# Later scheduling of the second gate's ada blocks (10 and 11) and of the next layer's early ada sums, with a new weight-load order, accumulators and PSUM bank

A Trainium2 kernel in raw Bass, reviewed for correctness before it was run.

## The reference

~~~python
import math
import jax, jax.numpy as jnp
from jax import lax
import numpy as np
D_MODEL = 1024
BATCH = 1
SEQ = 256
DEPTH = 2
HY_WIDTH = 768
HY_EMB = 33
HY_FFN = 64
HY_FAST_DECAY_PCT = 0.3
HY_SLOW_DECAY_PCT = 1.5
HY_TARGET = 1e-2
HEAD_DIM = 64
ATT_GROUPS = ((128, 1), (512, 4), (2048, 16))
HEADS_PER_GROUP = 4
N_HEADS = HEADS_PER_GROUP * len(ATT_GROUPS)
ATT_WIDTH = N_HEADS * HEAD_DIM
ATT_OUT = HEADS_PER_GROUP * HEAD_DIM
ROPE_THETA = 10000.0
N_BRANCHES = 2
IN_SPLITS = (3 * HY_WIDTH, ATT_WIDTH, ATT_WIDTH, ATT_WIDTH, D_MODEL, D_MODEL)
IN_COLS = sum(IN_SPLITS)
N_EXPERTS = 16
N_GROUPS = 4
EXPERTS_PER_GROUP = N_EXPERTS // N_GROUPS
TOP_K = 2
D_EXPERT = 512
NORM_EPS = 1e-6
MASK_VALUE = -1e30
kernel_name = "hybrid_hyena_dilated_attn_grouped_moe_encoder"
def rms_norm(x, g):
    xf = x.astype(jnp.float32)
    y = xf * lax.rsqrt(jnp.mean(xf * xf, axis=-1, keepdims=True) + NORM_EPS)
    return (y * g.astype(jnp.float32)).astype(x.dtype)
def modulate(h, shift, scale):
    return h * (1 + scale[:, None, :]) + shift[:, None, :]
def short_conv(u, w, b):
    L = u.shape[1]
    up = jnp.pad(u, ((0, 0), (1, 1), (0, 0)))
    return up[:, :L] * w[0] + up[:, 1:L + 1] * w[1] + up[:, 2:] * w[2] + b
def hyena_filters(L, w1, b1, w2, b2, w3, b3, w4, freq):
    f32 = jnp.float32
    t = jnp.linspace(0.0, 1.0, L, dtype=f32)[:, None]
    bands = (HY_EMB - 1) // 2
    w = 2.0 * math.pi * jnp.arange(L, dtype=f32)[:, None] / L
    f = jnp.linspace(1e-4, bands - 1, bands, dtype=f32)[None, :]
    z = jnp.concatenate([t, jnp.cos(f * w), -jnp.sin(f * w)], axis=-1)
    fr = freq.astype(f32)
    h = jnp.sin(fr * (z @ w1.astype(f32) + b1.astype(f32)))
    h = jnp.sin(fr * (h @ w2.astype(f32) + b2.astype(f32)))
    h = jnp.sin(fr * (h @ w3.astype(f32) + b3.astype(f32)))
    k = (h @ w4.astype(f32)).reshape(L, 2, HY_WIDTH)
    max_decay = math.log(HY_TARGET) / HY_FAST_DECAY_PCT
    min_decay = math.log(HY_TARGET) / HY_SLOW_DECAY_PCT
    deltas = jnp.linspace(min_decay, max_decay, HY_WIDTH, dtype=f32)
    decay = jnp.exp(-t * jnp.abs(deltas)[None, :])
    k = k * decay[:, None, :]
    return k[:, 0], k[:, 1]
def bidir_long_conv(z, k_fwd, k_bwd):
    L, C = k_fwd.shape
    kern = jnp.concatenate([k_fwd, jnp.zeros((1, C), jnp.float32), k_bwd[:0:-1]], axis=0)
    kf = jnp.fft.rfft(kern, axis=0)
    zf = jnp.fft.rfft(z.astype(jnp.float32), n=2 * L, axis=1)
    y = jnp.fft.irfft(zf * kf[None], n=2 * L, axis=1)[:, :L]
    return y.astype(z.dtype)
def hyena_mixer(u, w_sc, b_sc, w1, b1, w2, b2, w3, b3, w4, freq, hy_bias):
    L = u.shape[1]
    u = short_conv(u, w_sc, b_sc)
    x0, x1, v = jnp.split(u, 3, axis=-1)
    zv = v * x1
    k_fwd, k_bwd = hyena_filters(L, w1, b1, w2, b2, w3, b3, w4, freq)
    y = bidir_long_conv(zv, k_fwd, k_bwd) + zv * hy_bias
    return y * x0
def rope(x, pos):
    half = HEAD_DIM // 2
    inv = ROPE_THETA ** (-jnp.arange(half, dtype=jnp.float32) / half)
    ang = pos.astype(jnp.float32)[:, None] * inv[None, :]
    cos = jnp.cos(ang)[None, :, None, :]
    sin = jnp.sin(ang)[None, :, None, :]
    xf = x.astype(jnp.float32)
    a, b = xf[..., :half], xf[..., half:]
    return jnp.concatenate([a * cos - b * sin, b * cos + a * sin], axis=-1).astype(x.dtype)
def dilated_band_attention(q, k, v, dil, radius):
    B, L, H, Dh = q.shape
    Ls = L // dil
    nb = -(-Ls // radius)
    Lp = nb * radius
    def strided(t):
        return t.reshape(B, Ls, dil, H, Dh).transpose(0, 2, 3, 1, 4)
    pad4 = ((0, 0), (0, 0), (0, 0))
    qs = jnp.pad(strided(q), pad4 + ((0, Lp - Ls), (0, 0))).reshape(B, dil, H, nb, radius, Dh)
    kp = jnp.pad(strided(k), pad4 + ((radius, Lp - Ls + radius), (0, 0))).reshape(B, dil, H, nb + 2, radius, Dh)
    vp = jnp.pad(strided(v), pad4 + ((radius, Lp - Ls + radius), (0, 0))).reshape(B, dil, H, nb + 2, radius, Dh)
    def band(t):
        return jnp.concatenate([t[:, :, :, 0:nb], t[:, :, :, 1:nb + 1], t[:, :, :, 2:nb + 2]], axis=4)
    kb, vb = band(kp), band(vp)
    s = jnp.einsum('bghnqd,bghnkd->bghnqk', qs, kb, preferred_element_type=jnp.float32) * (Dh ** -0.5)
    blk = jnp.arange(nb)[:, None] * radius
    qpos = blk + jnp.arange(radius)[None, :]
    kpos = blk - radius + jnp.arange(3 * radius)[None, :]
    mask = ((jnp.abs(qpos[:, :, None] - kpos[:, None, :]) <= radius)
            & (kpos[:, None, :] >= 0) & (kpos[:, None, :] < Ls))
    s = jnp.where(mask, s, MASK_VALUE)
    m = jnp.max(s, axis=-1, keepdims=True)
    p = jnp.where(mask, jnp.exp(s - m), 0.0)
    den = jnp.maximum(jnp.sum(p, axis=-1, keepdims=True), 1e-30)
    o = jnp.einsum('bghnqk,bghnkd->bghnqd', (p / den).astype(v.dtype), vb)
    lse = (m + jnp.log(den))[..., 0]
    o = o.reshape(B, dil, H, Lp, Dh)[:, :, :, :Ls].transpose(0, 3, 1, 2, 4).reshape(B, L, H, Dh)
    lse = lse.reshape(B, dil, H, Lp)[:, :, :, :Ls].transpose(0, 3, 1, 2).reshape(B, L, H)
    return o, lse
def dilated_attention_mixer(q, k, v):
    B, L = q.shape[:2]
    outs, lses = [], []
    for g, (win, dil) in enumerate(ATT_GROUPS):
        sl = slice(g * HEADS_PER_GROUP, (g + 1) * HEADS_PER_GROUP)
        o, l = dilated_band_attention(q[:, :, sl], k[:, :, sl], v[:, :, sl], dil, win // (2 * dil))
        outs.append(o)
        lses.append(l)
    alpha = jax.nn.softmax(jnp.stack(lses, axis=0), axis=0)
    o = jnp.sum(alpha[..., None].astype(q.dtype) * jnp.stack(outs, axis=0), axis=0)
    return o.reshape(B, L, ATT_OUT)
def grouped_moe(h, router_w, router_bias, w1, w3, w2):
    B, L, D = h.shape
    t = h.reshape(B * L, D)
    scores = jax.nn.sigmoid(jnp.matmul(t, router_w, preferred_element_type=jnp.float32))
    biased = scores + router_bias.astype(jnp.float32)
    grp = biased.reshape(-1, N_GROUPS, EXPERTS_PER_GROUP)
    grp_score = jnp.sum(lax.top_k(grp, TOP_K)[0], axis=-1)
    sel = jnp.argmax(grp_score, axis=-1)
    in_grp = jnp.arange(N_GROUPS)[None, :] == sel[:, None]
    masked = jnp.where(in_grp[:, :, None], grp, MASK_VALUE).reshape(-1, N_EXPERTS)
    _, idx = lax.top_k(masked, TOP_K)
    wts = jnp.take_along_axis(scores, idx, axis=-1)
    wts = wts / jnp.sum(wts, axis=-1, keepdims=True)
    gates = jnp.sum(jax.nn.one_hot(idx, N_EXPERTS, dtype=jnp.float32) * wts[..., None], axis=1)
    gates = gates.astype(t.dtype)
    y = jnp.zeros_like(t)
    for e in range(N_EXPERTS):
        a = jax.nn.silu(t @ w1[e]) * (t @ w3[e])
        y = y + gates[:, e:e + 1] * (a @ w2[e])
    return y.reshape(B, L, D)
def setup_inputs(seed: int = 0) -> dict:
    key = jax.random.key(seed)
    ks = iter(jax.random.split(key, 32))
    def nrm(shape, scale):
        return jax.random.normal(next(ks), shape, jnp.float32) * scale
    D, E, F = D_MODEL, N_EXPERTS, D_EXPERT
    C3 = 3 * HY_WIDTH
    return {
        "x": nrm((BATCH, SEQ, D), 1.0),
        "c": nrm((BATCH, D), 1.0),
        "norm1_g": 1.0 + nrm((DEPTH, D), 0.02),
        "norm2_g": 1.0 + nrm((DEPTH, D), 0.02),
        "w_ada": nrm((DEPTH, D, 6 * D), D ** -0.5),
        "b_ada": nrm((DEPTH, 6 * D), 0.02),
        "w_in": nrm((DEPTH, D, IN_COLS), D ** -0.5),
        "w_sc": nrm((DEPTH, 3, C3), 3 ** -0.5),
        "b_sc": nrm((DEPTH, C3), 0.02),
        "hf_w1": nrm((DEPTH, HY_EMB, HY_FFN), HY_EMB ** -0.5),
        "hf_b1": nrm((DEPTH, HY_FFN), 0.1),
        "hf_w2": nrm((DEPTH, HY_FFN, HY_FFN), HY_FFN ** -0.5),
        "hf_b2": nrm((DEPTH, HY_FFN), 0.1),
        "hf_w3": nrm((DEPTH, HY_FFN, HY_FFN), HY_FFN ** -0.5),
        "hf_b3": nrm((DEPTH, HY_FFN), 0.1),
        "hf_w4": nrm((DEPTH, HY_FFN, 2 * HY_WIDTH), 0.01),
        "hf_freq": 1.0 + nrm((DEPTH, HY_FFN), 0.01),
        "hy_bias": nrm((DEPTH, HY_WIDTH), 0.5),
        "w_br_h": nrm((DEPTH, HY_WIDTH, D), HY_WIDTH ** -0.5),
        "w_br_a": nrm((DEPTH, ATT_OUT, D), ATT_OUT ** -0.5),
        "w_out": nrm((DEPTH, D, D), D ** -0.5),
        "router_w": nrm((D, E), D ** -0.5),
        "router_bias": nrm((E,), 0.01),
        "moe_w1": nrm((DEPTH, E, D, F), D ** -0.5),
        "moe_w3": nrm((DEPTH, E, D, F), D ** -0.5),
        "moe_w2": nrm((DEPTH, E, F, D), F ** -0.5),
        "final_g": 1.0 + nrm((D,), 0.02),
    }
def reference(x, c, norm1_g, norm2_g, w_ada, b_ada, w_in, w_sc, b_sc,
              hf_w1, hf_b1, hf_w2, hf_b2, hf_w3, hf_b3, hf_w4, hf_freq, hy_bias,
              w_br_h, w_br_a, w_out, router_w, router_bias, moe_w1, moe_w3, moe_w2, final_g):
    B, L, D = x.shape
    pos = jnp.arange(L)
    split_idx = [int(v) for v in np.cumsum(IN_SPLITS)[:-1]]
    c_act = jax.nn.silu(c)
    for i in range(DEPTH):
        mod = c_act @ w_ada[i] + b_ada[i]
        sh1, sc1, g1, sh2, sc2, g2 = jnp.split(mod, 6, axis=-1)
        h = modulate(rms_norm(x, norm1_g[i]), sh1, sc1)
        proj = h @ w_in[i]
        u_hy, q, k, v, gate_hy, gate_at = jnp.split(proj, split_idx, axis=-1)
        y_hy = hyena_mixer(u_hy, w_sc[i], b_sc[i], hf_w1[i], hf_b1[i], hf_w2[i], hf_b2[i],
                           hf_w3[i], hf_b3[i], hf_w4[i], hf_freq[i], hy_bias[i])
        q = rope(q.reshape(B, L, N_HEADS, HEAD_DIM), pos)
        k = rope(k.reshape(B, L, N_HEADS, HEAD_DIM), pos)
        v = v.reshape(B, L, N_HEADS, HEAD_DIM)
        y_at = dilated_attention_mixer(q, k, v)
        merged = (jax.nn.sigmoid(gate_hy) * (y_hy @ w_br_h[i])
                  + jax.nn.sigmoid(gate_at) * (y_at @ w_br_a[i]))
        x = x + g1[:, None, :] * (merged @ w_out[i])
        h = modulate(rms_norm(x, norm2_g[i]), sh2, sc2)
        x = x + g2[:, None, :] * grouped_moe(h, router_w, router_bias, moe_w1[i], moe_w3[i], moe_w2[i])
    return rms_norm(x, final_g)
_drawn_inputs = setup_inputs
def setup_inputs(seed=0):
    import zlib
    import numpy as np
    out = dict(_drawn_inputs(seed))
    spreads = {}
    factors = {'hf_freq': 8.0, 'final_g': 2.796}
    for name, (base, spread) in spreads.items():
        noise = np.random.default_rng([zlib.crc32(name.encode()), seed]).standard_normal(out[name].shape)
        drawn = base * np.exp(spread * noise) if base else spread * noise
        out[name] = __import__('jax').numpy.asarray(drawn.astype(out[name].dtype))
    for name, factor in factors.items():
        out[name] = (out[name] * factor).astype(out[name].dtype)
    return out
~~~

## The kernel before

This version passed the check below.

Parts that the change does not touch are left out, as marked.

~~~python
from collections import deque
from contextlib import ExitStack
import numpy as np
import concourse.bass as bass
from concourse import mybir
F32 = mybir.dt.float32
I32 = mybir.dt.int32
ALU = mybir.AluOpType
ACT = mybir.ActivationFunctionType
AX = mybir.AxisListType
P = 128
D = 1024
SEQ = 256
DEPTH = 2
NT = SEQ // P
ND = D // P
HY = 768
NH_CH = HY // P
NSC = 3 * NH_CH
EMB = 33
FFN = 64
HD = 64
HALF = HD // 2
GROUPS = 3
HPG = 4
HEADS = GROUPS * HPG
GW = HPG * HD
RADIUS = 64
DILATION = (1, 4, 16)
CLASSES = DILATION[1]
CLASS = SEQ // CLASSES
KEYS = SEQ + 2 * CLASS
UNITS = NT * HPG
NE = 16
NG = 4
EPG = NE // NG
TOP_K = 2
FE = 512
NF = FE // P
EPS = 1e-6
NEG = -1e30
FIRST = (0, NE - 1)
CAP_FIRST = 64
RANKED = NE - len(FIRST)
PLAN = (((0, 3), (13, 1)), ((1, 3), (12, 1)), ((2, 2), (8, 1), (9, 1)), ((4, 2), (5, 2)),
        ((3, 2), (10, 1), (11, 1)), ((6, 2), (7, 2)))
STEPS = 1 + len(PLAN)
RANKS = [()] + [tuple(r for r, _ in step) for step in PLAN]
TILES = [(0, 0, 1, 1)] + [tuple(e for e, (_, n) in enumerate(step) for _ in range(n)) for step in PLAN]
MOE = [(s, m, e) for s in range(STEPS) for m in range(3) for e in range(max(TILES[s]) + 1)]
TURNS = 2
W = 512
HW2 = HY // 2
TAPS = SEQ + 1
FOLD = P + 1
SCALE = HD ** -0.5
N_ADA = 6 * D // W
IN_A = 9
N_EARLY = 4
FILTER_C = 5
TAPS_STEP, SPECTRA_STEP = 3, 5
EXTRA_LAST = 3
RING = 6
C_ID = 0
C_ONE = C_ID + P
C_CT = C_ONE + P
C_ST = C_CT + NT * P
C_IC = C_ST + NT * P
C_NYQ = C_IC + NT * FOLD
C_IS = C_NYQ + FOLD
C_COS = C_IS + NT * FOLD
C_SIN = C_COS + SEQ
C_MASK = C_SIN + 2 * SEQ
C_TRI = C_MASK + NT * KEYS
C_IOTA = C_TRI + P
C_DESC = C_IOTA + P
C_STEP = C_DESC + NE
C_BASE = C_STEP + STEPS
C_CAP = C_BASE + NE
C_RBASE = C_CAP + NE
C_RCAP = C_RBASE + NE
C_UP = C_RCAP + NE
C_TWO = C_UP + EPG * EPG
C_ONCE = C_TWO + EPG
C_FOLD = C_ONCE + EPG
C_ALL = C_FOLD + NE
R_N1 = 0
R_WSC = R_N1 + ND
R_BSC = R_WSC + 3 * NSC
R_HYB = R_BSC + NSC
R_ALL = R_HYB + NH_CH
INV2PI = float(np.float32(1.0 / (2.0 * np.pi)))
MAGIC = 1.5 * 2.0 ** 23
N_MLP = 6
N_REST = 3
N_SMALL = 5 * DEPTH + 2
TWOPI_HI = 6.28125
TWOPI_LO = float(2.0 * np.pi - 6.28125)
PI_SAFE = 3.1415925
def constants():
# ... lines 101 to 121 left out
    tab[:, C_COS:C_COS + SEQ] = np.tile(np.cos(ang), (P // HALF, 1))
    tab[:, C_SIN:C_SIN + SEQ] = -np.tile(np.sin(ang), (P // HALF, 1))
    tab[:, C_SIN + SEQ:C_SIN + 2 * SEQ] = np.tile(np.sin(ang), (P // HALF, 1))
    row, j = np.arange(P) % CLASS, np.arange(CLASS)
    for t in range(NT):
# ... lines 127 to 130 left out
        tab[:, c + SEQ + CLASS:c + KEYS] = np.where(near, 0, NEG)
    tab[:, C_TRI:C_TRI + P] = np.triu(np.ones((P, P)), 1)
    tab[:, C_ONE:C_ONE + P] = 1.0
    tab[:, C_IOTA:C_IOTA + P] = np.arange(P)
# ... lines 135 to 140 left out
    for s, step in enumerate(PLAN):
        col = (s + 1) * P
        for r, n in step:
            tab[:, C_RBASE + r] = col
            tab[:, C_RCAP + r] = 32 * n
            col += 32 * n
    tab[:, C_UP:C_UP + EPG * EPG] = np.triu(np.ones((EPG, EPG)), 1).reshape(1, -1)
    tab[:, C_TWO:C_TWO + EPG] = TOP_K - 0.5 - np.arange(EPG)
    tab[:, C_ONCE:C_ONCE + EPG] = 0.5 - np.arange(EPG)
# ... lines 150 to 163 left out
def trunk_kernel(nc, t, out):
    with ExitStack() as ctx:
        def sb(name, shape, dt=F32):
            return ctx.enter_context(nc.sbuf_tensor(name, shape, dt))
        def sem(name):
            return ctx.enter_context(nc.semaphore(name))
# ... lines 170 to 184 left out
        KX = hy[:, 4 * HY:5 * HY]
# ... lines 186 to 218 left out
        AREA = 6656
# ... lines 220 to 297 left out
        bank = [ctx.enter_context(nc.psum_tensor(f"bank{i}", [P, 512], F32)) for i in range(8)]
# ... lines 299 to 343 left out
        v_ada = sem("v_ada")
        p_mod = sem("p_mod")
        v_mod = sem("v_mod")
        v_A1 = sem("v_A1")
        v_A2 = sem("v_A2")
# ... lines 349 to 422 left out
        p_half = sem("p_half")
        v_yS = sem("v_yS")
        p_sc = sem("p_sc")
        v_acc = sem("v_acc")
        def spill_sems(tag):
            return {n: sem(f"{n}_{tag}") for n in (
                "x_in", "x_sel", "x_hg", "x_ahg", "x_vhg", "x_up", "x_sil", "x_act", "x_turn", "x_aturn",
                "x_down", "x_yS", "x_sc", "x_acc", "x_sq")}
        spill = [spill_sems(L) for L in range(DEPTH)]
        def head(L):
            yield from (("ada", b) for b in range(N_EARLY) if L == 0)
            for b in range(8):
                yield from (("in", b), ("ada", N_EARLY + b))
            yield "in", 8
            yield "in", IN_A
            if L + 1 < DEPTH:
                yield from (("next", 0), ("in", IN_A + 1), ("next", 1), ("brh", 0), ("next", 2), ("brh", 1), ("next", 3))
            else:
                yield from (("in", IN_A + 1), ("brh", 0), ("brh", 1))
            yield from (("in", IN_A + 2), ("in", IN_A + 3), ("bra", 0), ("out", 0), ("out", 1))
        blocks = [(L,) + key for L in range(DEPTH)
                  for key in (*head(L), *(("moe", key) for key in MOE))]
        plan = {}
        def place_blocks():
            spaces = [r[:, :] for r in ring] + extra
            landings = [[0, 0] for _ in spaces]
            free = deque((r, None) for r in range(RING))
            for key in blocks:
                L, kind, b = key
                if (L, kind) == (DEPTH - 1, "moe") and b == (1, 0, 0):
                    free.extendleft(((RING + 1, None), (RING, None)))
                r, old = free.popleft()
                while r == RING + 1 and b[0] > EXTRA_LAST:
                    r, old = free.popleft()
                halves = []
# ... lines 458 to 467 left out
        for L, kind, b in blocks:
            if kind != "moe":
                loads.append((L, kind, b, None))
            elif b[2] == 0:
                loads += [(L, kind, b[0:2] + (e,), h) for h in range(2) for e in range(max(TILES[b[0]]) + 1)]
        def released(L, kind, b, half):
            if kind == "ada":
                return (p_ada, b + 1) if L == 0 and b < N_EARLY else (v_ada, L * N_ADA + b + 1)
            if kind == "next":
                return v_ada, (L + 1) * N_ADA + b + 1
            if kind == "in":
                if b < 4:
                    return p_u, L * NSC + 4 * b + 4
                if b < 7:
                    return p_qk, L * 6 + 2 * b - 7
                return (p_v, L * 3 + (1, 3)[b - 7]) if b < IN_A else (p_gate, L * 8 + 2 * (b - IN_A) + 2)
            if kind == "brh":
                return p_br, L * 8 + 2 * b + 2
            if kind == "bra":
                return p_br, L * 8 + 8
            if kind == "out":
                return p_wo, L * 4 + 2 * b + 2
            s, m, _ = b
            if half == 0:
                return p_half, (L * STEPS + s) * 3 + m + 1
            return (p_up, (L * STEPS + s) * 2 + 1 + m) if m < 2 else (p_down, (L * STEPS + s + 1) * 2)
        def acc(L, n):
            return acc_main[n % 2] if n >= N_EARLY else (acc_next if L else acc_start)[n % 2]
        def spectra_after(L, c):
            u = 2 * (c - FILTER_C)
            return range(u, u + 2) if L == 0 and c >= FILTER_C and u < 8 else ()
        def taps_after(L, c):
            return range(4 + 2 * c, 6 + 2 * c) if L == 0 and c < 2 else ()
        def nyquist_after(L, c):
            return L == 0 and c == FILTER_C + 4
        def taps_in(L, s, spot):
            return range(4 * spot, 4 * spot + 4) if L + 1 < DEPTH and s == TAPS_STEP else ()
        def spectra_in(L, s, spot):
            return range(4 * spot, 4 * spot + 4) if L + 1 < DEPTH and s == SPECTRA_STEP else ()
        def nyquist_in(L, s):
            return L + 1 < DEPTH and s == SPECTRA_STEP + 1
        def filter_bank(L, n):
            return bank[(5, 4 if L else 7)[n]]
# ... lines 511 to 518 left out
        def _(sp):
# ... lines 520 to 523 left out
            for L, kind, b, half in loads:
                _, _, old, r = plan[L, kind, b]
                dst, landing, _ = slot(L, kind, b, half or 0)
                if old:
                    done, value = released(*old, half)
                    sp.wait_ge(done, value)
                elif half:
                    pass
                elif r == RING:
                    sp.wait_ge(p_br, (L + 1) * 8)
                elif r > RING:
                    sp.wait_ge(v_wo, (L + 1) * 4)
                if kind == "bra":
                    sp.dma_start(dst[:, 0:2 * D].rearrange("p (k f) -> p k f", f=D),
                                 t["w_br_a"][L, :, :].rearrange("(k p) f -> p k f", p=P)).then_inc(landing, 16)
                elif kind == "brh":
                    sp.dma_start(dst[:, 0:NH_CH * W].rearrange("p (k f) -> p k f", f=W),
                                 t["w_br_h"][L, :, b * W:(b + 1) * W].rearrange("(k p) f -> p k f", p=P))\
                      .then_inc(landing, 16)
                elif kind == "moe":
                    s, m, e = b
                    if (m, e, half) == (0, 0, 0):
# ... lines 546 to 554 left out
                else:
                    l = L + (kind == "next")
                    src = {"ada": t["w_ada"], "next": t["w_ada"], "in": t["w_in"], "out": t["w_out"]}[kind]
                    sp.dma_start(dst[:, :].rearrange("p (k f) -> p k f", f=W),
                                 src[l, :, b * W:(b + 1) * W].rearrange("(k p) f -> p k f", p=P)).then_inc(landing, 16)
# ... lines 560 to 611 left out
        def _(pe):
            def mm(dst, lhsT, rhs, start, stop):
                return pe.matmul(dst, lhsT, rhs, start=start, stop=stop, skip_group_check=True)
            for L in range(DEPTH):
                def landed(kind, b):
                    w, landing, value = slot(L, kind, b)
                    pe.wait_ge(landing, value)
                    return w
                def block_of(kind, b):
                    return landed(kind, b)[:, :].rearrange("p (k f) -> p k f", f=W)
                def ada_post(n, l=L):
                    pe.wait_ge(v_ada, l * N_ADA + n + 1)
                    part = acc(l, n)
                    if n // 2 in (2, 5):
                        q = (n // 2 == 5) * 2 + n % 2
                        if q >= 1:
                            pe.wait_ge(v_mod, l * 4 + q)
                        elif l == 0:
                            pe.wait_ge(a_ks, 8)
                        mm(bank[7][:, :], ones, part, True, True).then_inc(p_mod, 1)
                    else:
                        for j in range(4):
                            last = mm(bank[0 if l else 6][:, n * 4 + j:n * 4 + j + 1], part[:, j * P:(j + 1) * P],
                                      ones[:, 0:1], True, True)
                        last.then_inc(p_mod, 1)
                def ada_post_part(n, k):
                    if k == 0:
                        pe.wait_ge(v_ada, L * N_ADA + n + 1)
                    half = slice(n % 2 * 64, n % 2 * 64 + 64)
                    last = mm(bank[6][half, (n // 2) * ND + k:(n // 2) * ND + k + 1], acc(L, n)[:, k::ND],
                              ones[:, 0:1], True, True)
                    if k == ND - 1:
                        last.then_inc(p_mod, 1)
                def ada(n):
                    w = block_of("ada", n)
                    if n >= 1:
                        pe.wait_ge(v_ada, n)
# ... lines 649 to 662 left out
                def taps(u, l):
# ... lines 664 to 667 left out
                    if u >= 2:
                        pe.wait_ge(v_kt, l * 12 + u - 1)
                    first = (0, FOLD)[lt] if b == 0 else (1, P)[lt]
                    mm(filter_bank(l, n)[:, 0:HW2], fh[l * FFN:(l + 1) * FFN, first:first + P],
                       hw4(l, b, n), True, True).then_inc(p_kt, 1)
                def spectrum(u, l):
                    b, m, n = u // 4, u // 2 % 2, u % 2
# ... lines 675 to 679 left out
                    mm(filter_bank(l, n)[:, 0:HW2], (ctab, stab)[b][:, m, :],
                       decays[l][:, b, (m + b) % 2, n * HW2:(n + 1) * HW2], True, True).then_inc(p_ks, 1)
                if L == 0:
                    pe.wait_ge(s_id, 16)
                    pe.wait_ge(s_mlp, 16 * N_MLP)
                    pe.transpose(bank[4][:, 0:4], hrow, ident[0:4, 0:4]).then_inc(p_hv, 1)
                    mm(bank[7][:, 0:TAPS], hw1[:, :, :].rearrange("k l n -> k (l n)"), zpos[0:EMB, :], True, True)\
                        .then_inc(p_fil, 1)
                    pe.wait_ge(s_c, 16)
                    pe.transpose(bank[0][:, 0:ND], crow, ident[0:ND, 0:ND]).then_inc(p_c, 1)
                    pe.wait_ge(s_mlp23, 16 * 2)
                    for s, w in ((1, hw2), (2, hw3)):
                        pe.wait_ge(a_fh, s)
                        settle(pe)
                        for l in range(DEPTH):
                            rows = slice(l * FFN, (l + 1) * FFN)
                            last = mm(bank[7][rows, 0:TAPS], w[rows, :], fh[rows, :], True, True)
                        last.then_inc(p_fil, 1)
                    pe.wait_ge(v_c, 2)
                    pe.wait_ge(v_vec, 1)
                    ada(0)
                    taps(0, 0)
                    taps(1, 0)
                    ada(1)
                    taps(2, 0)
                    taps(3, 0)
# ... lines 706 to 708 left out
                    pe.transpose(bank[6][:, DEPTH * P:DEPTH * P + DEPTH * 6 * ND], brow[:, :],
                                 ident[0:DEPTH * 6 * ND, 0:DEPTH * 6 * ND]).then_inc(p_vec, 1)
                    ada(2)
                    pe.wait_ge(v_vec, 4)
                    ada_post(0)
                    ada_post(1)
                    transposes_to_h()
                    ada_post(2)
                    ada(3)
                    ada_post(3)
                else:
                    transposes_to_h()
                for c in range(NSC):
# ... lines 722 to 724 left out
                    for k in range(ND):
                        if c == 0 and k % 2 == 0:
                            pe.wait_ge(v_hT, L * 4 + k // 2 + 1)
                        last = mm(bank[c % 4][:, 0:SEQ], w[:, k, (c % 4) * P:(c % 4 + 1) * P], hT[:, k, :],
                                  k == 0, k == ND - 1)
                        if c == 16 and k < ND - 1:
                            ada_post_part(6, k)
                    last.then_inc(p_u, 1)
# ... lines 733 to 738 left out
                    if c in (9, 12):
                        ada_post(4 + (c - 9) // 3)
                def project(g, post=None, xx_post=1):
                    col = NSC * P + g * GW
# ... lines 743 to 746 left out
                    for xx in range(2):
                        for k in range(ND):
                            for hh in range(HPG):
                                a = o + hh * HD + xx * HALF
                                last = mm(bank[4 + g % 2][hh * HALF:(hh + 1) * HALF, xx * SEQ:(xx + 1) * SEQ],
                                          w[:, k, a:a + HALF], hT[:, k, :], k == 0, k == ND - 1)
                            if post is not None and xx == xx_post and (xx, k) != (1, ND - 1):
                                ada_post_part(post, k)
                    last.then_inc(p_qk, 1)
                    if post is not None and xx_post:
                        ada_post_part(post, ND - 1)
                def conv_turn():
# ... lines 759 to 767 left out
                def conv_spectrum(u):
# ... lines 769 to 773 left out
                    for s, tab in enumerate((ctab, stab)):
                        last = mm(bank[2 * (u % 2) + s][:, 0:HW2], tab[:, m, :],
                                  ztok[:, (m + s) % 2, n * HW2:(n + 1) * HW2], True, True)
                    last.then_inc(p_z, 1)
                def conv_back(c):
# ... lines 779 to 783 left out
                    even, odd = bank[c % 4][:, 0:FOLD], bank[c % 4][:, FOLD:2 * FOLD]
                    mm(bank[c % 4][:, 0:2 * FOLD], Ks[:, 0, part], istab_both, True, False)
                    mm(even, Kr[:, 0, part], ictab[:, 0, :], False, False)
                    mm(even, Ks[:, 1, part], istab[:, 1, :], False, True)
                    last = mm(odd, Kr[:, 1, part], ictab[:, 1, :], False, True)
                    last.then_inc(p_y, 1)
                pe.wait_ge(v_kx, (L + 1) * 2)
# ... lines 791 to 794 left out
                conv_spectrum(1)
                project(2)
                conv_spectrum(2)
                conv_spectrum(3)
                project(3, 8)
                pe.wait_ge(s_rest, 16 * N_REST)
                for c in range(4):
                    conv_back(c)
                project(4)
                for c in range(4, NH_CH):
                    conv_back(c)
                project(5, 9, 0)
                ada_post(10)
                pe.wait_ge(v_sh, L + 1)
                pe.wait_ge(v_y, (L + 1) * NH_CH)
                mm(bank[1][:, 0:NE], ones, shift_sum, True, True).then_inc(p_sh, 1)
                def near_values():
                    w = block_of("in", 7)
                    for tt in range(NT):
                        for k in range(ND):
                            last = mm(bank[6][:, tt * GW:(tt + 1) * GW], hT[:, k, tt * P:(tt + 1) * P], w[:, k, GW:W],
                                      k == 0, k == ND - 1)
                    last.then_inc(p_v, 1)
                def class_values(pair):
                    w = block_of("in", 8)
# ... lines 820 to 844 left out
                def turn_prob(u):
                    pe.wait_ge(v_p, L * UNITS + u + 1)
                    if u:
                        pe.wait_ge(a_pt, L * UNITS + u)
                    for b in range(KEYS // P):
                        last = pe.transpose(bank[5][:, b * P:(b + 1) * P], prob[:, u, b * P:(b + 1) * P], ident)
                    last.then_inc(p_pt, 1)
                def values(u):
                    tt, hh = u // HPG, u % HPG
                    pe.wait_ge(a_pt, L * UNITS + u + 1)
                    rows, cols = slice(hh % 2 * HD, hh % 2 * HD + HD), slice(hh * HD, (hh + 1) * HD)
                    o = hh // 2 * SEQ + tt * P
                    for kt in range(NT):
                        mm(bank[6][rows, o:o + P], v0[:, kt, cols], pT[:, kt * P:(kt + 1) * P], kt == 0, False)
                    for c in range(2):
                        last = mm(bank[6][rows, o + c * CLASS:o + (c + 1) * CLASS], v12[:, 2 * tt + c, cols],
                                  pT[:, SEQ + c * CLASS:SEQ + (c + 1) * CLASS], False, True)
                    last.then_inc(p_o, 1)
                def gate(q, tt, half):
                    w = block_of("in", IN_A + q)
                    if q >= 1 and half == 0:
                        pe.wait_ge(a_gate, L * 8 + 2 * q + tt - 1)
                    for k in range(4 * half, 4 * half + 4):
                        last = mm(bank[(7, 4)[tt]][:, :], hT[:, k, tt * P:(tt + 1) * P], w[:, k, :],
                                  k == 0, k == ND - 1)
                    if half:
                        last.then_inc(p_gate, 1)
                pe.wait_ge(v_A2, L + 1)
                near_values()
                ada_post(11)
                pe.wait_ge(v_qk, (L + 1) * 6)
                pe.wait_ge(v_shl, L + 1)
                scores(0)
                pe.wait_ge(v_mod, (L + 1) * 4)
                class_values(0)
                scores(1)
                class_values(1)
                pe.wait_ge(a_v, (L + 1) * 3)
                for u in range(UNITS):
                    turn_prob(u)
                    gate(u // 4, u // 2 % 2, u % 2)
                    values(u)
                    if L + 1 < DEPTH and u in (3, 5):
                        ada_post((u - 3) // 2, L + 1)
                def branch(q, w, src, ks, o):
                    for tt in range(NT):
                        if q >= 1:
                            pe.wait_ge(v_br, L * 8 + 2 * q + tt - 1)
                        for k in range(ks):
                            last = mm(bank[2 + tt][:, :], src[:, k, tt * P:(tt + 1) * P], w[:, k, o:o + W],
                                      k == 0, k == ks - 1)
                        last.then_inc(p_br, 1)
                for q in range(2):
                    wv = landed("brh", q)[:, 0:NH_CH * W].rearrange("p (k f) -> p k f", f=W)
                    branch(q, wv, x0T, NH_CH, 0)
                    if L + 1 < DEPTH:
                        ada_post(2 + q, L + 1)
                for q in (2, 3):
                    for tt in range(NT):
                        gate(q, tt, 0)
                        gate(q, tt, 1)
                wv = landed("bra", 0)[:, 0:2 * D].rearrange("p (k f) -> p k f", f=D)
                pe.wait_ge(a_yat, L + 1)
                branch(2, wv, yatT, 2, 0)
                branch(3, wv, yatT, 2, W)
                for k in range(ND):
                    if k % 4 == 0:
                        pe.wait_ge(v_br, L * 8 + 6 + k // 2)
                    for tt in range(NT):
                        last = pe.transpose(bank[(5, 6, 7, 4)[k // 2]][:, (k % 2) * SEQ + tt * P:(k % 2) * SEQ + (tt + 1) * P],
                                            merged[:, tt, k * P:(k + 1) * P], ident)
                    if k % 2:
                        last.then_inc(p_mt, 1)
                if L + 1 < DEPTH:
# ... lines 919 to 939 left out
                for n in range(2):
                    w = block_of("out", n)
                    for tt in range(NT):
                        for k in range(ND):
                            if n == 0 and tt == 0 and k % 2 == 0:
                                pe.wait_ge(a_mt, L * 4 + k // 2 + 1)
                            if n == 1 and tt == 1 and k == ND // 2:
                                turn_x(0)
                            last = mm(bank[2 * n + tt][:, :], mT[:, k, tt * P:(tt + 1) * P], w[:, k, :],
# ... lines 949 to 953 left out
                for tt in range(NT):
                    pe.wait_ge(a_part, L * NT + tt + 1)
                    last = mm(bank[2][:, tt * NE:(tt + 1) * NE], part[:, tt, :], fold, True, True)
                last.then_inc(p_lg, 1)
                pe.wait_ge(v_oh, L + 1)
                mm(bank[5][:, 0:2 * NE], tri, rt[oh], True, False)
                mm(bank[5][:, NE:2 * NE], ones, rb[oh][:, 0, :], False, True).then_inc(p_pos, 1)
                mm(bank[6][:, 0:NE], ones, rb[oh][:, 0, :], True, False)
                mm(bank[6][:, 0:NE], ones, rb[oh][:, 1, :], False, True).then_inc(p_cnt, 1)
                def gather(s):
                    pe.wait_ge(v_sel, L * STEPS + s + 1)
# ... lines 965 to 972 left out
                def up(s, which):
                    n = L * STEPS + s
                    ws = [slot(L, "moe", (s, which, e))[0].rearrange("p (k f) -> p k f", f=FE) for e in range(max(TILES[s]) + 1)]
                    for k in range(ND):
                        if k % (ND // 2) == 0:
                            for e in range(len(ws)):
                                _, landing, value = slot(L, "moe", (s, which, e), k // (ND // 2))
                                pe.wait_ge(landing, value)
                        if which == 0 and k == 0:
                            pe.wait_ge(a_hg, n + 1)
                        if which == 0 and k == 4:
                            pe.wait_ge(v_hg, n + 1)
                        for j in range(4):
# ... lines 986 to 1016 left out
                def scatter(s):
# ... lines 1018 to 1020 left out
                    for tt in range(NT):
                        for h in range(2):
                            if tt == 0:
                                pe.wait_ge(v_yS, n * 2 + h + 1)
                            if n:
                                pe.wait_ge(v_acc, (n - 1) * 4 + k + 1)
                            if L + 1 < DEPTH and k == 2 and s + 1 in (TAPS_STEP, TAPS_STEP + 1):
                                pe.wait_ge(v_kt, (L + 1) * 12 + 4 * (s + 2 - TAPS_STEP))
                            if L + 1 < DEPTH and k == 2 and s + 1 in (SPECTRA_STEP, SPECTRA_STEP + 1):
                                pe.wait_ge(a_ks, (L + 1) * 8 + 4 * (s + 2 - SPECTRA_STEP))
                            k += 1
                            mm(bank[2 + 2 * tt + h][:, :], selT[:, tt * P:(tt + 1) * P],
                               yS[:, h * W:(h + 1) * W], True, True).then_inc(p_sc, 1)
                def next_filter(s, spot):
                    if taps_in(L, s, spot) or spectra_in(L, s, spot):
# ... lines 1036 to 1059 left out
                with pe.If(over > 0):
                    X = spill[L]
# ... lines 1062 to 1104 left out
        def _(sc):
# ... lines 1106 to 1114 left out
            for L in range(DEPTH):
# ... lines 1116 to 1175 left out
                for u in range(UNITS):
                    sc.wait_ge(p_pt, L * UNITS + u + 1)
                    if u:
                        sc.wait_ge(p_o, L * UNITS + u)
                    sc.activation(pT, bank[5][:, 0:KEYS], ACT.Copy).then_inc(a_pt, 1)
                    if u % 2:
                        open_gate(u // 4, u // 2 % 2)
                sc.wait_ge(p_o, (L + 1) * UNITS)
                for c in range(2):
                    last = sc.activation(yatT[:, c, :].rearrange("p (j r) -> p r j", r=CLASSES),
# ... lines 1186 to 1263 left out
                with sc.If(over > 0):
                    X = spill[L]
# ... lines 1266 to 1310 left out
        def _(dv):
# ... lines 1312 to 1324 left out
            for L in range(DEPTH):
                vT = vTs[L]
                def ada_copy(n):
                    dv.wait_ge(p_ada, n + 1)
                    if n >= 2:
                        dv.wait_ge(p_mod, n - 1)
                    dv.tensor_copy(acc(L, n), bank[4][:, :]).then_inc(v_ada, 1)
                def ada_part(n, k, l=L, kind="ada"):
                    w, landing, value = slot(L, kind, n)
                    part, c = acc(l, n), cpad[:, k, 0:1]
                    wk = w[:, k * W:(k + 1) * W]
                    if k == 0:
                        dv.wait_ge(landing, value)
                        if n >= 2:
                            dv.wait_ge(p_mod, l * N_ADA + n - 1)
                        link(dv.tensor_scalar(part, wk, c, None, ALU.mult))
                    elif k < ND - 1:
                        link(dv.scalar_tensor_tensor(part, wk, c, part, ALU.mult, ALU.add))
                    else:
                        dv.scalar_tensor_tensor(part, wk, c, part, ALU.mult, ALU.add).then_inc(v_ada, 1)
                def ada_parts(first, start, stop):
                    for i in range(start, stop):
                        ada_part(first + i // ND, i % ND)
                def ada_gate(n):
                    if n // 2 in (2, 5):
                        g = g1b if n // 2 == 2 else g2b
                        cols = slice((n % 2) * W, (n % 2 + 1) * W)
                        dv.wait_ge(s_gbias, (L + 1) * 32)
                        dv.wait_ge(p_mod, L * N_ADA + n + 1)
                        dv.tensor_tensor(g[:, cols], bank[7][:, :], g[:, cols], ALU.add).then_inc(v_mod, 1)
                def norm():
                    if L:
                        dv.wait_ge(a_chain, L * 4 + 1)
                        dv.tensor_tensor(ss[:, :], ssq[:, 0, :], ssq[:, 1, :], ALU.add).then_inc(v_ss, 1)
                        dv.wait_ge(v_ss, L)
                    dv.wait_ge(a_sq, L * 2 + 1)
                    rsqrt(link)
                    dv.sem_inc(v_rs, 1)
                    return dv.tensor_scalar(xn[:, 0, :], x[:, 0, :], rs[:, 0:1], None, ALU.mult)
                def to_h():
                    for j in range(4):
                        dv.wait_ge(p_tr, L * 8 + j + 1)
# ... lines 1367 to 1380 left out
                def shift_and_scale(l):
                    dv.wait_ge(p_mod, l * N_ADA + N_EARLY)
                    cols = slice(0, 2 * ND)
                    link(dv.tensor_tensor(modT[:, cols], bank[0 if l else 6][:, cols], bT[:, l, cols], ALU.add))
# ... lines 1385 to 1438 left out
                for c in range(NSC):
# ... lines 1440 to 1457 left out
                    for u in taps_after(L, c):
                        decayed(u, L)
                    if L == 0 and c in (2, 3):
                        butterfly(0, c - 2)
                    if c and nyquist_after(L, c - 1):
                        nyquist_row(L)
                    if c >= 2:
                        ada_parts(4, 2 * (c - 2), 2 * (c - 2) + 2)
                    if c in (11, 14):
                        ada_gate(4 + (c - 11) // 3)
                def second_shift_and_scale():
                    dv.wait_ge(p_mod, L * N_ADA + 10)
                    cols = slice(3 * ND, 5 * ND)
                    link(dv.tensor_tensor(modT[:, cols], bank[6][:, cols], b2[:, L, :, :].rearrange("p a k -> p (a k)"),
# ... lines 1472 to 1522 left out
                def softmax(tt):
                    part = slice(tt * HPG, (tt + 1) * HPG)
                    for hh in range(HPG):
                        u = tt * HPG + hh
                        dv.wait_ge(p_s, L * UNITS + u + 1)
                        settle(dv)
                        last = dv.tensor_tensor_reduce(out=prob[:, u, :], in0=bank[hh][:, 0:KEYS], in1=mask[:, tt, :],
                                                       scale=1.0, scalar=-3e38, op0=ALU.add, op1=ALU.max,
                                                       accum_out=stat[:, 0, u:u + 1])
                    link(last)
                    dv.tensor_scalar(stat[:, 2, part], stat[:, 0, part], -SCALE, None, ALU.mult).then_inc(v_s, 1)
                    dv.wait_ge(a_p, L * NT + tt + 1)
                    link(dv.tensor_scalar(stat[:, 1, part], stat[:, 1, part], 1e-30, None, ALU.max))
                    link(dv.reciprocal(stat[:, 3, part], stat[:, 1, part]))
                    for u in range(tt * HPG, (tt + 1) * HPG):
                        dv.tensor_scalar(prob[:, u, :], prob[:, u, :], stat[:, 3, u:u + 1], None, ALU.mult)\
                          .then_inc(v_p, 1)
                dv.wait_ge(v_u, (L + 1) * NSC)
                if L == 0:
                    dv.wait_ge(s_rest, 16 * N_REST)
                rope(0)
                ada_parts(8, 0, 7)
                rope(1)
                conv_product(0)
                conv_product(1)
                ada_parts(8, 7, 11)
                rope(2)
                conv_product(2)
                conv_product(3)
                ada_parts(8, 11, 15)
                rope(3)
                for c in range(4):
                    conv_out(c)
                ada_parts(8, 15, 23)
                rope(4)
                for c in range(4, NH_CH):
                    conv_out(c)
                ada_parts(8, 23, 30)
                second_shift_and_scale()
                rope(5)
                dv.wait_ge(p_sh, L + 1)
                dv.tensor_copy(shift_logit, bank[1][:, 0:NE]).then_inc(v_shl, 1)
                ada_parts(8, 30, 32)
                ada_gate(10)
                ada_gate(11)
                for tt in range(NT):
                    softmax(tt)
                if L + 1 < DEPTH:
                    for n in range(N_EARLY):
                        for k in range(ND):
                            ada_part(n, k, L + 1, "next")
                for q in range(4):
                    if q == 2:
                        if L + 1 < DEPTH:
                            shift_and_scale(L + 1)
                        link(dv.memset(routerA, 0.0))
                        dv.tensor_tensor(routerA[:, :, 0:NE], router[:, :, :],
                                         A2[:, :].unsqueeze(2).to_broadcast([P, ND, NE]), ALU.mult).then_inc(v_ra, 1)
                    for tt in range(NT):
                        dv.wait_ge(a_gate, L * 8 + 2 * q + tt + 1)
                        dv.wait_ge(p_br, L * 8 + 2 * q + tt + 1)
                        cols = slice((q % 2) * W, (q % 2 + 1) * W)
                        if q < 2:
                            dv.tensor_tensor(merged[:, tt, cols], bank[2 + tt][:, :], sg[:, q % 2, tt, :], ALU.mult)\
                              .then_inc(v_br, 1)
                        else:
# ... lines 1589 to 1763 left out
                with dv.If(over > 0):
                    X = spill[L]
# ... lines 1766 to 1804 left out
            L = DEPTH
# ... lines 1806 to 1816 left out
_INS = ["x", "c", "norm1_g", "norm2_g", "w_ada", "b_ada", "w_in", "w_sc", "b_sc", "hf_w1", "hf_b1", "hf_w2", "hf_b2",
        "hf_w3", "hf_b3", "hf_w4", "hf_freq", "hy_bias", "w_br_h", "w_br_a", "w_out", "router_w", "router_bias",
        "moe_w1", "moe_w3", "moe_w2", "final_g"]
def kernel(**inputs):
# ... lines 1821 to 1824 left out
    for name in _INS:
        a = np.ascontiguousarray(inputs[name])
        arrays[f"in_{name}_dram"] = a
        t[name] = nc.dram_tensor(f"in_{name}_dram", a.shape, mybir.dt.from_np(a.dtype), kind="ExternalInput").ap()
    for name, a in zip(("cst", "decay", "zpos"), constants()):
        arrays[f"in_{name}_dram"] = a
        t[name] = nc.dram_tensor(f"in_{name}_dram", a.shape, F32, kind="ExternalInput").ap()
    out = nc.dram_tensor("out_0_dram", (1, SEQ, D), F32, kind="ExternalOutput").ap()
# ... lines 1833 to 1836 left out
~~~

## The change

The change takes the two ada column blocks that form the MoE gate `g2` out of the hyena/rope phase and sums them on the Vector engine after the softmax, since `g2b` is not needed until the MoE. The next layer's four early sums are spread between the branch merges instead of running as one lump. Load order, accumulator choice, PSUM bank and PE post positions move with them, so weight streaming and both engines stay busier.

~~~diff
--- before.py
+++ after.py
@@ -56,8 +56,9 @@
 SCALE = HD ** -0.5
 N_ADA = 6 * D // W
 IN_A = 9
 N_EARLY = 4
+N_LATE = 10
 FILTER_C = 5
 TAPS_STEP, SPECTRA_STEP = 3, 5
 EXTRA_LAST = 3
 RING = 6
@@ -431,16 +432,21 @@
         spill = [spill_sems(L) for L in range(DEPTH)]
         def head(L):
             yield from (("ada", b) for b in range(N_EARLY) if L == 0)
             for b in range(8):
-                yield from (("in", b), ("ada", N_EARLY + b))
-            yield "in", 8
-            yield "in", IN_A
-            if L + 1 < DEPTH:
-                yield from (("next", 0), ("in", IN_A + 1), ("next", 1), ("brh", 0), ("next", 2), ("brh", 1), ("next", 3))
-            else:
-                yield from (("in", IN_A + 1), ("brh", 0), ("brh", 1))
-            yield from (("in", IN_A + 2), ("in", IN_A + 3), ("bra", 0), ("out", 0), ("out", 1))
+                yield "in", b
+                if N_EARLY + b < N_LATE:
+                    yield "ada", N_EARLY + b
+            yield from (("in", 8), ("in", IN_A), ("ada", N_LATE), ("in", IN_A + 1), ("ada", N_LATE + 1))
+            for b in range(2):
+                if L + 1 < DEPTH:
+                    yield "next", b
+                yield "brh", b
+            for b in range(2):
+                if L + 1 < DEPTH:
+                    yield "next", 2 + b
+                yield "in", IN_A + 2 + b
+            yield from (("bra", 0), ("out", 0), ("out", 1))
         blocks = [(L,) + key for L in range(DEPTH)
                   for key in (*head(L), *(("moe", key) for key in MOE))]
         plan = {}
         def place_blocks():
@@ -491,9 +497,11 @@
             if half == 0:
                 return p_half, (L * STEPS + s) * 3 + m + 1
             return (p_up, (L * STEPS + s) * 2 + 1 + m) if m < 2 else (p_down, (L * STEPS + s + 1) * 2)
         def acc(L, n):
-            return acc_main[n % 2] if n >= N_EARLY else (acc_next if L else acc_start)[n % 2]
+            if N_EARLY <= n < N_LATE:
+                return acc_main[n % 2]
+            return (acc_next if L or n >= N_LATE else acc_start)[n % 2]
         def spectra_after(L, c):
             u = 2 * (c - FILTER_C)
             return range(u, u + 2) if L == 0 and c >= FILTER_C and u < 8 else ()
         def taps_after(L, c):
@@ -627,9 +635,9 @@
                         if q >= 1:
                             pe.wait_ge(v_mod, l * 4 + q)
                         elif l == 0:
                             pe.wait_ge(a_ks, 8)
-                        mm(bank[7][:, :], ones, part, True, True).then_inc(p_mod, 1)
+                        mm(bank[7 if n < N_LATE else 1][:, :], ones, part, True, True).then_inc(p_mod, 1)
                     else:
                         for j in range(4):
                             last = mm(bank[0 if l else 6][:, n * 4 + j:n * 4 + j + 1], part[:, j * P:(j + 1) * P],
                                       ones[:, 0:1], True, True)
@@ -803,9 +811,8 @@
                 project(4)
                 for c in range(4, NH_CH):
                     conv_back(c)
                 project(5, 9, 0)
-                ada_post(10)
                 pe.wait_ge(v_sh, L + 1)
                 pe.wait_ge(v_y, (L + 1) * NH_CH)
                 mm(bank[1][:, 0:NE], ones, shift_sum, True, True).then_inc(p_sh, 1)
                 def near_values():
@@ -870,23 +877,21 @@
                     if half:
                         last.then_inc(p_gate, 1)
                 pe.wait_ge(v_A2, L + 1)
                 near_values()
-                ada_post(11)
                 pe.wait_ge(v_qk, (L + 1) * 6)
                 pe.wait_ge(v_shl, L + 1)
                 scores(0)
-                pe.wait_ge(v_mod, (L + 1) * 4)
                 class_values(0)
                 scores(1)
                 class_values(1)
                 pe.wait_ge(a_v, (L + 1) * 3)
                 for u in range(UNITS):
                     turn_prob(u)
                     gate(u // 4, u // 2 % 2, u % 2)
                     values(u)
-                    if L + 1 < DEPTH and u in (3, 5):
-                        ada_post((u - 3) // 2, L + 1)
+                    if u == UNITS - 2:
+                        ada_post(N_LATE)
                 def branch(q, w, src, ks, o):
                     for tt in range(NT):
                         if q >= 1:
                             pe.wait_ge(v_br, L * 8 + 2 * q + tt - 1)
@@ -896,14 +901,18 @@
                         last.then_inc(p_br, 1)
                 for q in range(2):
                     wv = landed("brh", q)[:, 0:NH_CH * W].rearrange("p (k f) -> p k f", f=W)
                     branch(q, wv, x0T, NH_CH, 0)
-                    if L + 1 < DEPTH:
-                        ada_post(2 + q, L + 1)
+                    if q == 0:
+                        ada_post(N_LATE + 1)
+                    elif L + 1 < DEPTH:
+                        ada_post(0, L + 1)
                 for q in (2, 3):
                     for tt in range(NT):
                         gate(q, tt, 0)
                         gate(q, tt, 1)
+                        if L + 1 < DEPTH and q + tt < 4:
+                            ada_post(q + tt - 1 if q == 2 else 3, L + 1)
                 wv = landed("bra", 0)[:, 0:2 * D].rearrange("p (k f) -> p k f", f=D)
                 pe.wait_ge(a_yat, L + 1)
                 branch(2, wv, yatT, 2, 0)
                 branch(3, wv, yatT, 2, W)
@@ -1334,9 +1343,9 @@
                     part, c = acc(l, n), cpad[:, k, 0:1]
                     wk = w[:, k * W:(k + 1) * W]
                     if k == 0:
                         dv.wait_ge(landing, value)
-                        if n >= 2:
+                        if n >= 2 or kind == "next":
                             dv.wait_ge(p_mod, l * N_ADA + n - 1)
                         link(dv.tensor_scalar(part, wk, c, None, ALU.mult))
                     elif k < ND - 1:
                         link(dv.scalar_tensor_tensor(part, wk, c, part, ALU.mult, ALU.add))
@@ -1350,9 +1359,9 @@
                         g = g1b if n // 2 == 2 else g2b
                         cols = slice((n % 2) * W, (n % 2 + 1) * W)
                         dv.wait_ge(s_gbias, (L + 1) * 32)
                         dv.wait_ge(p_mod, L * N_ADA + n + 1)
-                        dv.tensor_tensor(g[:, cols], bank[7][:, :], g[:, cols], ALU.add).then_inc(v_mod, 1)
+                        dv.tensor_tensor(g[:, cols], bank[7 if n < N_LATE else 1][:, :], g[:, cols], ALU.add).then_inc(v_mod, 1)
                 def norm():
                     if L:
                         dv.wait_ge(a_chain, L * 4 + 1)
                         dv.tensor_tensor(ss[:, :], ssq[:, 0, :], ssq[:, 1, :], ALU.add).then_inc(v_ss, 1)
@@ -1540,40 +1549,44 @@
                 dv.wait_ge(v_u, (L + 1) * NSC)
                 if L == 0:
                     dv.wait_ge(s_rest, 16 * N_REST)
                 rope(0)
-                ada_parts(8, 0, 7)
+                ada_parts(8, 0, 4)
                 rope(1)
                 conv_product(0)
                 conv_product(1)
-                ada_parts(8, 7, 11)
+                ada_parts(8, 4, 8)
                 rope(2)
                 conv_product(2)
                 conv_product(3)
-                ada_parts(8, 11, 15)
+                ada_parts(8, 8, 12)
                 rope(3)
                 for c in range(4):
                     conv_out(c)
-                ada_parts(8, 15, 23)
+                ada_parts(8, 12, 16)
                 rope(4)
                 for c in range(4, NH_CH):
                     conv_out(c)
-                ada_parts(8, 23, 30)
                 second_shift_and_scale()
                 rope(5)
                 dv.wait_ge(p_sh, L + 1)
                 dv.tensor_copy(shift_logit, bank[1][:, 0:NE]).then_inc(v_shl, 1)
-                ada_parts(8, 30, 32)
-                ada_gate(10)
-                ada_gate(11)
                 for tt in range(NT):
                     softmax(tt)
-                if L + 1 < DEPTH:
-                    for n in range(N_EARLY):
+                ada_parts(N_LATE, 0, 2 * ND)
+                ada_gate(N_LATE)
+                def next_sums(first, stop):
+                    for n in range(first, stop if L + 1 < DEPTH else first):
                         for k in range(ND):
                             ada_part(n, k, L + 1, "next")
                 for q in range(4):
+                    if q == 0:
+                        ada_gate(N_LATE + 1)
+                        next_sums(0, 1)
+                    if q == 1:
+                        next_sums(1, 2)
                     if q == 2:
+                        next_sums(2, N_EARLY)
                         if L + 1 < DEPTH:
                             shift_and_scale(L + 1)
                         link(dv.memset(routerA, 0.0))
                         dv.tensor_tensor(routerA[:, :, 0:NE], router[:, :, :],
~~~

## The check

The check is the build for the chip, then a run in the instruction-level simulator with its race detector on. The run must end, and the outputs must be finite and agree with the reference within bounds. The ways it can end:

A. it passes
B. a data race: two accesses to the same memory (SBUF, PSUM or DRAM) that nothing orders, a PSUM bank conflict among them
C. a semaphore race: a wait that different increments can meet, or an increment or clear that is not ordered with a wait and can change what the wait sees
D. deadlock or hang: instructions wait on each other for ever, whether the build finds the cycle, the simulator stops, or the run times out
E. NaN or inf turns up in an output or on the way
F. wrong values: finite, but they differ from the reference by more than the check allows
G. a read of memory that was never written or still holds another tile's data, or an access out of bounds
H. the build refuses the kernel: no space, an operand or instruction that the hardware rules do not allow, or a check of the builder such as low-precision accumulation
I. the chip stops the program with an error

## The review, before the run

**Load ring (deadlock).** Layer 0's head still has 34 blocks and layer 1's still 26, so the MoE enters the ring at the same phase. Part of the placement code is not shown; this assumes the six slots rotate first in, first out.

In layer 0 the new order gives these releases:
- `ada10` (20) takes `in5`'s slot (`p_qk` 3), `in10` (21) takes `ada9`'s (`v_ada` 10), and `ada11` (22) takes `in6`'s (`p_qk` 5).
- `next0` takes `in7`'s (`p_v` 1), `brh0` takes `in8`'s (`p_v` 3), `next1` takes `in9`'s (`p_gate` 2), and `brh1` takes `ada10`'s (`v_ada` 11).
- `next2` takes `in10`'s (`p_gate` 4), `in11` takes `ada11`'s (`v_ada` 12), `next3` takes `next0`'s (`v_ada` 13), and `in12` takes `brh0`'s (`p_br` 2).
- `bra` waits `v_ada` 14, `out0` waits `p_br` 4, and `out1` waits `v_ada` 15.

No release needs a block loaded later. Layer 1 holds too: `in12` waits `v_ada` 23 and `out0` waits `v_ada` 24.

**PE against DVE (deadlock).**
- After the softmax, DVE sums 10 and 11. These need only `p_mod` 9 and 10, which PE gave in projections 3 and 5.
- `ada_gate(10)` waits for `p_mod` 11, posted at `u == UNITS - 2`. That post needs `v_ada` 11 and `v_mod` 2, both already reached.
- `ada_gate(11)` waits for the post after `branch(0)`, which has no `v_br` wait.
- `next_sums(0, 1)` gives `v_ada` 13. Merge q=0 releases `branch(1)`, and then `ada_post(0, L + 1)` gives `p_mod` 13.
- Next 2 needs 13. Next 3 needs 14, posted after `gate(2,0)` from `v_ada` 14.
- `shift_and_scale(L + 1)` needs `p_mod` 16, posted after `gate(3,0)`. That gate needs `a_gate` 5, and the `sg` half it refills was released by merge q=0.
- `q + tt - 1 if q == 2 else 3` under `q + tt < 4` yields exactly 1, 2, 3.

The chain closes without a cycle.

**Counts.** `p_mod` still rises in order 0..11 and then 12..15, as does `v_ada`. `v_mod` still rises four per layer, from gates 4, 5, 10 and 11.

**Accumulators.** `acc_next[0]` now serves 10, next 0 and next 2; `acc_next[1]` serves 11, next 1 and next 3. The widened guard `if n >= 2 or kind == "next"` waits for `p_mod` 11, 12, 13 and 14, which in each case is the post that read that buffer last. Layer 1's blocks 10 and 11 wait for 21 and 22, beyond the old readers at 15 and 16.

**Bank 1.** `shift_logit` is copied out before `v_shl`, which PE awaits. The softmax reads bank 1 before DVE raises `v_ada` 11, which `ada_post(10)` awaits. Post 11 waits for `v_mod` `l * 4 + 3`, meaning gate 10 has read the bank. `out` with n=0, tt=1 writes bank 1 after PE has seen `v_br` increments that follow gate 11 on DVE. By the Trainium skill's PSUM page a write may not overlap another engine's access to the same bank and quadrant; each pair here is ordered.

**Bank 7.** The removed `pe.wait_ge(v_mod, (L + 1) * 4)` appears to have kept `class_values` off a bank gate 11 was still reading. The last gate read of bank 7 is now gate 5, at c = 14. PE waits for `v_qk` and `v_shl`, both later on DVE.

**Bank 0.** It collects next-layer columns until `shift_and_scale`. Gates use banks 7 and 4, branches use 2 and 3, and `out` comes after `v_br`.

**Earlier sums.** Blocks 8 and 9 still finish at the same DVE points, ahead of `project(3, 8)` and `project(5, 9, 0)`. Arithmetic, shapes and dtypes are unchanged, and DVE's self-dependences keep their `link`.

**Least trust.** The storage behind `acc_next` is not shown. It now lives in layer 1 as well, and longer in layer 0. The earlier version already wrote it straight after the softmax and read it through both `brh` branches. An alias with `prob`, `sg`, `yatT` or `merged` would therefore already have raced. A `routerA` alias would still be fenced by the `p_mod` waits.

Chances: A 79%, B 8%, C 1%, D 5%, E 1%, F 4%, G 1%, H 1%, I 0%.

Forecast: A

## The result

The version passed the check. It also gave the right result on a Trainium2 chip.

## An earlier try

An earlier version of this change gave wrong values:

~~~text
output 0 (1, 256, 1024): relative error 1.004e+00 (under 2e-2 is asked for); farthest at (0, 25, 883): 15.329071998596191 for -5.245853900909424
~~~

From that version to this one:

~~~diff
--- before.py
+++ after.py
@@ -1354,19 +1354,19 @@
                 def ada_parts(first, start, stop):
                     for i in range(start, stop):
                         ada_part(first + i // ND, i % ND)
                 def ada_gate(n):
                     if n // 2 in (2, 5):
                         g = g1b if n // 2 == 2 else g2b
                         cols = slice((n % 2) * W, (n % 2 + 1) * W)
                         dv.wait_ge(s_gbias, (L + 1) * 32)
                         dv.wait_ge(p_mod, L * N_ADA + n + 1)
-                        dv.tensor_tensor(g[:, cols], bank[7][:, :], g[:, cols], ALU.add).then_inc(v_mod, 1)
+                        dv.tensor_tensor(g[:, cols], bank[7 if n < N_LATE else 1][:, :], g[:, cols], ALU.add).then_inc(v_mod, 1)
                 def norm():
                     if L:
                         dv.wait_ge(a_chain, L * 4 + 1)
                         dv.tensor_tensor(ss[:, :], ssq[:, 0, :], ssq[:, 1, :], ALU.add).then_inc(v_ss, 1)
                         dv.wait_ge(v_ss, L)
                     dv.wait_ge(a_sq, L * 2 + 1)
                     rsqrt(link)
                     dv.sem_inc(v_rs, 1)
                     return dv.tensor_scalar(xn[:, 0, :], x[:, 0, :], rs[:, 0:1], None, ALU.mult)
~~~

## Which parts matter

Each of these was run through the same check:

- the change without its part at lines 631 to 874 (from `mm(bank[7][:, :], ones, part, True, True).then_inc(p_mod, 1)`) of the kernel before: deadlocked ("DeadlockException: Deadlock detected! / simulate(): machine quiescent with 18 timeline(s) still parked — deadlock: /   core 0 I-1091: parked on SemWait { wait: SyncWait { sync_type: semaphore, id: 180, ant_name: Some("p_br"), wait_mode: sem_ge_imm, wait_value: Some(8), wait_reg: None }, receive_overhead_ns: 8 }")
- the change without its part at lines 878 to 901 (from `pe.wait_ge(v_mod, (L + 1) * 4)`) of the kernel before: deadlocked ("DeadlockException: Deadlock detected! / simulate(): machine quiescent with 16 timeline(s) still parked — deadlock: /   core 0 I-1091: parked on SemWait { wait: SyncWait { sync_type: semaphore, id: 180, ant_name: Some("p_br"), wait_mode: sem_ge_imm, wait_value: Some(8), wait_reg: None }, receive_overhead_ns: 8 }")
- the change without its part at lines 906 to 1354 (from `wv = landed("bra", 0)[:, 0:2 * D].rearrange("p (k f) -> p k f", f=D)`) of the kernel before: deadlocked ("DeadlockException: Deadlock detected! / simulate(): machine quiescent with 62 timeline(s) still parked — deadlock: /   core 0 I-1091: parked on SemWait { wait: SyncWait { sync_type: semaphore, id: 180, ant_name: Some("p_br"), wait_mode: sem_ge_imm, wait_value: Some(8), wait_reg: None }, receive_overhead_ns: 8 }")

## Why

**Both sides name the same bank.** PE posts blocks 10 and 11 with `bank[7 if n < N_LATE else 1][:, :]`, and `ada_gate` reads with the same expression. The earlier try differed only in the read, which was `bank[7][:, :]`; its relative error was 1.004. By count, PE's last write to bank 7 before either gate is `gate(1, 0)`, at u = 4 and 5, and its next is `gate(2, 0)`, after `branch(1)`. So `g2b` got gate pre-activations plus bias: finite and wrong. Every semaphore count stayed correct.

**Posts must follow their sums, without holding work the sums need.** Three runs with a part left out all deadlocked. Each quotes an instruction with the same id, I-1091, parked on `p_br` 8, so each stopped before layer 0's eighth branch increment. That waiter is downstream, and its engine cannot be told from the lines printed. The cycles below come from code order.

- *Without 631 to 874.* PE runs `project(5, 9, 0)`, the old `ada_post(10)`, then the matmul that raises `p_sh`. DVE runs `dv.wait_ge(p_sh, L + 1)`, the softmaxes, then `ada_parts(N_LATE, 0, 2 * ND)`. PE waits for `v_ada` 11 before raising `p_sh`; DVE waits for `p_sh` before raising `v_ada` 11.
- *Without 878 to 901.* PE runs `scores(0)`, `pe.wait_ge(v_mod, (L + 1) * 4)`, then `scores(1)`. DVE runs `softmax(0)`, `softmax(1)`, then gates 10 and 11. PE waits for `v_mod` 4 while gates 4 and 5 have given 2; DVE's `softmax(1)` waits for the scores PE has not issued. Even past that, no post of block 10 or 11 remains for `ada_gate` to meet.
- *Without 906 to 1354.* PE runs `ada_post(0, L + 1)`, gates 2 and 3, `branch(2)`, then `branch(3)`. DVE at q = 2 runs `next_sums(2, N_EARLY)` before that merge. Next block 3 waits for `p_mod` 14, but no post follows the thirteenth before `branch(3)`. PE's `branch(3)` waits for `v_br` 5, which that merge would give.

In the full change the chain closes: `p_mod` 11 comes at u = 6, 12 after `branch(0)`, 13 after `branch(1)`, and 14 to 16 in the gate loop.

**Bank 1 reuse.** Softmax reads it before `v_ada` 11, which post 10 awaits. Post 11 waits for `v_mod` 3, which gate 10 raises after reading. `out` writes it after PE has awaited `v_br` 8, later on DVE than gate 11. Dropping the `v_mod` wait would let post 11 overwrite block 10's sums (not run).

**Bank 7 without the removed wait.** The last gate read there is now block 5's, in the c loop. PE awaits `v_qk` and `v_shl`, later on DVE, before `class_values(0)` writes the bank.

**Accumulators.** `acc_next` is shared by 10, 11 and the next sums. For next 2 and 3 the waits are 13 and 14, the posts that last read each buffer. For next 0 and 1 the widened guard asks for 11 and 12, which DVE already awaited in `ada_gate(10)` and `ada_gate(11)`. On the shown order that addition changes nothing; it was not run alone.

**Not settled.** The new load order, the `acc` choice and the DVE schedule were not left out singly. The left-out parts bundle lines: PE's bank choice and the DVE guard were never isolated. The storage of `acc_next` is in lines left out; only the passing runs speak for it.

## On a chip

This version also gave the right result on a Trainium2 chip, so what stays open is other timings than those of that run. The Trainium skill's page "PSUM — Partial Sum Buffer" says that two engines overlapping on one bank and quadrant raise an error and can give wrong data; that the reuse of banks 1 and 7 cannot overlap rests on the waits in the code.

## The review in hindsight

The review forecast A, and A was the result. The deciding step was the walk through `p_mod` 9 to 16 against the DVE order. All three deadlocked runs broke a link in that walk: the early `ada_post(10)`, the restored `v_mod` 4 wait with the lost late posts of 10 and 11, and the lost posts in the gate loop.

It has one real gap. Under "Bank 1" it treats gate 10 as the reader of bank 1, but never sets the PE line beside the `ada_gate` line to show that both pick the bank with the same condition. That pairing is exactly where the earlier try failed, with every wait still met. Its 4% for wrong values had no such check written down behind it.

It rightly says that the guard `if n >= 2 or kind == "next"` waits for 11 to 14. For n = 0 and 1 the two `ada_gate` waits earlier on DVE already give 11 and 12, so the guard decides nothing there.

Its doubt about `acc_next` storage was fair, since the allocation is in lines left out, and the run raised no race.

## What to carry to other kernels

When a producer is moved to another PSUM bank, find every reader and compare the bank expressions side by side; the earlier try met every wait and still read another matmul's data. When a sum is moved later on one engine, move its post and any wait on its result too, then list what each engine issues after each wait: a post or a wait left at the old place deadlocked here. Check also that each guard on a reused buffer has a post that reaches its count.
